# A change to a kernel

A Trainium2 kernel in raw Bass. Each change is traced through the code before it is run; then its result is given, and at the end why.

## The inputs

From the reference program:

~~~python
D_MODEL = 1024
BATCH = 1
SEQ = 512
DEPTH = 1
N_HEADS = 8
HEAD_DIM = 64
ATTN_WIDTH = N_HEADS * HEAD_DIM
MOBA_BLOCK = 256
MOBA_TOPK = 3
Q_CHUNK = 128
POOL_WINDOWS = (2, 4, 8, 16)
N_POOL_GROUPS = len(POOL_WINDOWS)
POOL_WIDTH = D_MODEL // 2
POOL_GROUP_IN = POOL_WIDTH // N_POOL_GROUPS
POOL_GROUP_OUT = D_MODEL // N_POOL_GROUPS
N_BRANCHES = 2
IN_PROJ_WIDTH = 3 * ATTN_WIDTH + POOL_WIDTH + N_BRANCHES * D_MODEL
N_EXPERT_GROUPS = 4
EXPERTS_PER_GROUP = 8
N_EXPERTS = N_EXPERT_GROUPS * EXPERTS_PER_GROUP
TOP_K_INNER = 2
EXPERT_HIDDEN = 256
N_ADA = 6
EPS = 1e-6
kernel_name = "hybrid_moba_pool_hiermoe_adaln"
_drawn_inputs = setup_inputs
def setup_inputs(seed: int = 0) -> dict:
    key = jax.random.key(seed)
    ks = jax.random.split(key, 24)
    f32 = jnp.float32
    L, D = DEPTH, D_MODEL
    def nrm(k, shape, s):
        return jax.random.normal(k, shape, f32) * s
    return {
        "x": nrm(ks[0], (BATCH, SEQ, D), 1.0),
        "c": nrm(ks[1], (BATCH, D), 1.0),
        "w_ada": nrm(ks[2], (L, D, N_ADA * D), 0.5 * D ** -0.5),
        "b_ada": nrm(ks[3], (L, N_ADA * D), 0.01),
        "norm1": 1.0 + nrm(ks[4], (L, D), 0.05),
        "w_in": nrm(ks[5], (L, D, IN_PROJ_WIDTH), D ** -0.5),
        "q_norm": 1.0 + nrm(ks[6], (L, HEAD_DIM), 0.05),
        "k_norm": 1.0 + nrm(ks[7], (L, HEAD_DIM), 0.05),
        "w_attn_up": nrm(ks[8], (L, ATTN_WIDTH, D), ATTN_WIDTH ** -0.5),
        "w_pool": nrm(ks[9], (L, N_POOL_GROUPS, POOL_GROUP_IN, POOL_GROUP_OUT), POOL_GROUP_IN ** -0.5),
        "pool_scale": 1.0 + nrm(ks[10], (L, D), 0.1),
        "w_out": nrm(ks[11], (L, D, D), D ** -0.5),
        "norm2": 1.0 + nrm(ks[12], (L, D), 0.05),
        "w_router_g": nrm(ks[13], (L, D, N_EXPERT_GROUPS), D ** -0.5),
        "b_router_g": nrm(ks[14], (L, N_EXPERT_GROUPS), 0.01),
        "w_router_e": nrm(ks[15], (L, D, N_EXPERTS), D ** -0.5),
        "b_router_e": nrm(ks[16], (L, N_EXPERTS), 0.01),
        "w1": nrm(ks[17], (L, N_EXPERT_GROUPS, EXPERTS_PER_GROUP, D, EXPERT_HIDDEN), D ** -0.5),
        "w3": nrm(ks[18], (L, N_EXPERT_GROUPS, EXPERTS_PER_GROUP, D, EXPERT_HIDDEN), D ** -0.5),
        "w2": nrm(ks[19], (L, N_EXPERT_GROUPS, EXPERTS_PER_GROUP, EXPERT_HIDDEN, D), EXPERT_HIDDEN ** -0.5),
    }
def setup_inputs(seed=0):
    import zlib
    import numpy as np
    out = dict(_drawn_inputs(seed))
    spreads = {}
    factors = {'b_ada': 4.5,
     'norm1': 5.324,
     'q_norm': 8.0,
     'k_norm': 8.0,
     'pool_scale': 3.319,
     'norm2': 3.939,
     'b_router_g': 8.0,
     'b_router_e': 8.0}
    for name, (base, spread) in spreads.items():
        noise = np.random.default_rng([zlib.crc32(name.encode()), seed]).standard_normal(out[name].shape)
        drawn = base * np.exp(spread * noise) if base else spread * noise
        out[name] = __import__('jax').numpy.asarray(drawn.astype(out[name].dtype))
    for name, factor in factors.items():
        out[name] = (out[name] * factor).astype(out[name].dtype)
    return out
~~~

## The kernel

This version passes the check below. Parts that the changes do not touch are left out, as marked.

~~~python
from contextlib import ExitStack
import concourse.bass as bass
from concourse import mybir
F32 = mybir.dt.float32
F32R = mybir.dt.float32r
BF16 = mybir.dt.bfloat16
I32 = mybir.dt.int32
ALU = mybir.AluOpType
ACT = mybir.ActivationFunctionType
AX = mybir.AxisListType
P = 128
T, D = 512, 1024
TT, KT = T // P, D // P
HEADS, HD = 8, 64
# ... lines 15 to 27 left out
CH = 512
# ... lines 29 to 35 left out
def hybrid_trunk(nc, x, c, w_ada, b_ada, norm1, w_in, q_norm, k_norm, w_attn_up, w_pool, pool_scale, w_out,
# ... lines 37 to 39 left out
    ada_v = w_ada.rearrange("l (p k) n -> (l p) k n", k=KT)
    bada_v = b_ada.rearrange("l (j p k) -> (l p) j k", k=KT, p=P)
    win_v = w_in.rearrange("l (k p) n -> (l p) k n", p=P)
# ... lines 43 to 52 left out
    with ctx:
# ... lines 54 to 57 left out
        bank = ctx.enter_context(nc.psum_tensor("bank", [P, 8, CH], F32))
        xs = sb("xs", [P, TT, D])
        hT_at = nc.sbuf_base
        hT = sb("hT", [P, KT, T])
# ... lines 62 to 69 left out
        acc = sb("acc", [P, 2, D])
        probs = sb("probs", [P, 2, 2, CH])
        ident = sb("ident", [P, P])
        ones = sb("ones", [P, P])
# ... lines 74 to 80 left out
        cols = sb("cols", [P, 12, KT])
        ab1 = sb("ab1", [P, 2, KT])
        ab2 = sb("ab2", [P, 2, KT])
        xrel = sb("xrel", [P, 2 * TT])
        xv = sb("xv", [P, 8])
# ... lines 86 to 133 left out
        AR = arena[:, :]
        OU = late[:, 0:8192]
        MG = late[:, 8192:12288]
        mergedT = MG.rearrange("p (k t) -> p k t", k=KT)
        slot = [carve(AR, 0, 4096), OU[:, 0:4096], OU[:, 4096:8192], carve(AR, 4096, 4096),
# ... lines 139 to 145 left out
        qn = carve(AR, 22528, 2, AW)
        PT = carve(AR, 22528, 2, 2, TT, P)
# ... lines 148 to 154 stand in the diff
        h2T = probs[:, :, :, :].rearrange("p a b c -> p (a b c)").rearrange("p (u k t) -> p u k t", u=2, k=KT)
        IDX_GROUPS = [range(0, 2), range(2, 4), range(4, PAIRS)]
# ... lines 157 to 161 left out
        HT = hT[:, :, :].rearrange("p a b -> p (a b)")
        PR = probs[:, :, :, :].rearrange("p a b c -> p (a b c)")
        xg = [HT[:, 0:D], HT[:, D:2 * D]]
        xgT = [carve(HT, 3072, KT, P), carve(HT, 2048, KT, P)]
        xg_of = lambda q: PR[:, D:2 * D] if q == 1 else xg[q % 2]
# ... lines 167 to 169 left out
        for qs, starts in zip(IDX_GROUPS, ([g1b[:, 512 + 128 * t:] for t in range(TT)],
                                           [HT[:, 128 * t:] for t in range(TT)],
                                           [acc[:, 1, :], HT[:, 3072:], g1b[:, :], PR[:, 0:]])):
            e_ = 2 * len(qs)
# ... lines 174 to 180 stand in the diff
        hs = [carve(g1b[:, :], 768, F), carve(g1b[:, :], 512, F)]
# ... lines 182 to 191 left out
        w2s = [[r[:, a + D * ft:a + D * (ft + 1)] for ft in range(FT)]
               for r, a in [(r, 0 if s == 1 else 4096) for s, r in enumerate(ring)] + [(extra, 0)]]
        w2s.append([extra[:, 2 * D:3 * D], PR[:, 0:D]])
# ... lines 195 to 214 left out
        work = worker(RT, 2 * D)
# ... lines 216 to 226 left out
        posf = work(2, TT)
# ... lines 228 to 241 stand in the diff
        def slot_of(k):
            return SLOT[at[k]]
        def turn_of(k):
            return SLOT[:at[k] + 1].count(slot_of(k))
        STEPS = HP * TT
        slot_loaded = [sem(f"slot_loaded{i}") for i in range(5)]
# ... lines 248 to 262 left out
        xT_ready = sem("xT_ready")
        hT_dve = sem("hT_dve")
        hT_act = sem("hT_act")
        ada_used = sem("ada_used")
        ada_rows_done = sem("ada_rows_done")
        ada_rows_out = sem("ada_rows_out")
        ada_cols_done = sem("ada_cols_done")
        ab1_ready = sem("ab1_ready")
        vecs_ready = sem("vecs_ready")
        first_half_loaded = sem("first_half_loaded")
# ... lines 273 to 289 left out
        qk_sq = sem("qk_sq")
# ... lines 291 to 375 left out
        C_, N1, N2, PS, BA = 0, 1, 2, 3, 4
# ... lines 377 to 380 left out
        def overflow_blocks(eng, n, body, before=None, after=None):
# ... lines 382 to 397 left out
        SIDE = ([("g1", 0), ("g1", 1), ("cols", 1)] + [("B", m) for m in range(KT)]
                + [("cols", 0), ("g2", 0), ("g2", 1)] + [("A", m) for m in range(KT)])
# ... lines 400 to 406 stand in the diff
        def drained(eng, u):
            if u < U_V:
                eng.wait_ge(unit_drained_dve, u + 1)
            else:
                eng.wait_ge(unit_drained_act, u - U_V + 1)
        @block.sync
        def _(sp):
            sp.dma_start(cols[:, C_, :], c.rearrange("b (p k) -> (b p) k", k=KT)).then_inc(c_loaded, 16)
            for n, k in enumerate(CHUNKS):
# ... lines 416 to 422 stand in the diff
                        pass
                    elif old[0] == "in":
                        units = 4 * (IN.index(old) + 1)
                        if units <= U_K:
                            sp.wait_ge(unit_done, units)
                        elif units <= U_P:
                            sp.wait_ge(cL_ready, KT * IN.index(old))
                        else:
                            sp.wait_ge(wL_ready, units - U_P)
                    elif old in ADA_NOW:
                        sp.wait_ge(ada_rows_done, ADA_NOW.index(old) + 1)
                    else:
# ... lines 435 to 449 stand in the diff
                else:
# ... lines 451 to 456 stand in the diff
                sp.dma_start(w13[s][:, 1].rearrange("p k f -> p (k f)"), w3_v[e]).then_inc(w13_loaded[s], 16)
            def load13_half(e, s, half):
                n = KT * F // 2
                for w, src in enumerate((w1_v, w3_v)):
                    dst = w13[s][:, w].rearrange("p k f -> p (k f)")[:, n * half:n * (half + 1)]
                    sp.dma_start(dst, src[e][:, n * half:n * (half + 1)]).then_inc(
                        w13_loaded[s] if half else w13_first[s // 2], 16)
            def load2(e, fts=range(FT)):
                s = e % RING2
                if s < RING2 - 1:
                    if s < RING:
                        dst = ring[s][:, 0:2 * D] if s == 1 else ring[s][:, 4096:4096 + 2 * D]
                    else:
                        dst = extra[:, 0:2 * D]
                    sp.dma_start(dst, w2_v[e]).then_inc(w2_loaded[s], 16)
                else:
                    for ft in fts:
                        sp.dma_start(w2s[s][ft], w2_v[e][:, D * ft:D * (ft + 1)]).then_inc(w2_loaded[s], 16)
# ... lines 475 to 526 left out
            def overflow(b):
                e = sp.value_load(xtab[0:1, bass.ds(b, 1)], min_val=0, max_val=E - 1)
                for src, dst in ((w1_v, w13[0][:, 0].rearrange("p k f -> p (k f)")),
                                 (w3_v, w13[0][:, 1].rearrange("p k f -> p (k f)")),
                                 (w2_v, ring[0][:, 4096:4096 + 2 * D])):
                    sp.dma_start(dst, src[bass.ds(e, 1)].rearrange("o p n -> (o p) n")).then_inc(x_loaded_w, 16)
# ... lines 533 to 538 left out
            def overflow_zeros():
                sp.wait_ge(x_zeros, 1)
                sp.dma_start(y2_d.rearrange("(p n) d -> p n d", p=P),
                             ysb[1].unsqueeze(1).broadcast_to([P, 2 * T // P, D])).then_inc(y2_zeroed, 16)
# ... lines 543 to 554 left out
            for n in range(2 * TT):
                t, w = n % TT, slice(CH * (n // TT), CH * (n // TT + 1))
# ... lines 557 to 560 left out
        def _(pe):
            mm = nc.tensor.matmul
            def chunk_here(k):
                pe.wait_ge(slot_loaded[slot_of(k)], 16 * turn_of(k))
            def x_transposes(ks, t):
                for k in ks:
                    last = nc.tensor.transpose(bank[:, k, P * t:P * (t + 1)],
                                               xn[:, t, P * k:P * (k + 1)], ident[:, :])
                last.then_inc(xT_ready, 1)
# ... lines 570 to 582 stand in the diff
                        pe.wait_ge(hT_act if k % 2 else hT_dve, k // 2 + 1)
                    if u == U_K:
                        pe.wait_ge(hL_ready, k + 1)
# ... lines 586 to 592 stand in the diff
                        mm(bank[:, u % 2, :], hH[:, k, m:m + P], cH[:, k, :], start=k == 0, stop=False)
                        mm(bank[:, u % 2, :], hH[:, k, m:m + P], cL[:, k, :], start=False, stop=False)
                        last = mm(bank[:, u % 2, :], hL[:, k, m:m + P], cH[:, k, :], start=False, stop=k == 7)
                        if u == U_V - 1 and k < KT - 1:
                            last.then_inc(cH_used, 1)
                    else:
                        b = u % 2
                        mm(bank[:, b, :], wH[:, b, k, :], hH[:, k, :], start=k == 0, stop=False)
                        mm(bank[:, b, :], wH[:, b, k, :], hL[:, k, :], start=False, stop=False)
                        last = mm(bank[:, b, :], wL[:, b, k, :], hH[:, k, :], start=False, stop=k == 7)
                if h == 1:
                    last.then_inc(unit_done, 1)
# ... lines 605 to 636 left out
            def pv(a):
# ... lines 638 to 643 left out
                q = slice(P * (a % 4), P * (a % 4) + P)
# ... lines 645 to 649 left out
            def side(*k):
                n = side_no[k]
                b = side_bank(n)
                if n > FIRST_A + 1:
# ... lines 654 to 660 stand in the diff
                    last = mm(bank[:, b, :], ones[:, :], acc[:, k[0] == "g2", CH * k[1]:CH * (k[1] + 1)],
                              start=True, stop=True)
                elif k[0] == "B":
                    m = k[1]
                    pe.wait_ge(pooled, m // 2 + 1)
                    if m == 0:
                        pe.wait_ge(late_loaded, 16 * LATE)
                    last = mm(bank[:, b, :], pw[:, m // 2, P * (m % 2):P * (m % 2) + P], pT[:, m // 2, :],
                              start=True, stop=True)
                elif k[0] == "cols":
                    v = k[1]
                    pe.wait_ge(ada_used, 4 if v else 6)
                    for h in range(2):
                        r = 64 * v + 32 * h
                        last = mm(bank[r:r + 32, b, :], ones[:, 0:32], acc[:, v, CH * h:CH * (h + 1)],
                                  start=True, stop=True, tile_position=(0, r))
                else:
                    m = k[1]
                    if m == 0:
                        pe.wait_ge(side_drained, n)
                    pe.wait_ge(aL_ready, HP + m + 1)
                    uH, uL = up_parts(m)
                    for kk in range(HP):
                        mm(bank[:, b, :], uH[:, kk, :], aH[:, kk, :], start=kk == 0, stop=False)
# ... lines 685 to 708 stand in the diff
                for _ in range(count):
# ... lines 710 to 741 stand in the diff
                if 1 <= u <= U_V:
# ... lines 743 to 751 stand in the diff
                if u == U_GA + 1:
                    side("cols", 0)
                if u in (27, 29):
                    side("g2", (u - 27) // 2)
            for m in range(KT):
                side("A", m)
            def project(t, h):
# ... lines 759 to 761 left out
                ts = slice(P * t, P * (t + 1))
# ... lines 763 to 778 left out
            def router(t):
# ... lines 780 to 784 left out
                mm(o, ones[0:1, :], br[:, :], start=False, stop=True).then_inc(logits_ready, 1)
# ... lines 786 to 1014 left out
        def _(act):
            sc = nc.scalar
            act.dma_start(vecs[0:KT, :], norm1.rearrange("b (k p) -> (b k) p", p=P)).then_inc(small_loaded, 16)
            act.dma_start(vecs[KT:32, :], b_ada.rearrange("l (k p) -> (l k) p", p=P)[0:32 - KT]).then_inc(small_loaded, 16)
            act.dma_start(cols[:, N2, :], norm2.rearrange("b (p k) -> (b p) k", k=KT)).then_inc(small_loaded, 16)
            act.dma_start(cols[:, BA:BA + 6, :], bada_v).then_inc(small_loaded, 16)
            for h in range(2):
                r = slice(HD * h, HD * (h + 1))
# ... lines 1023 to 1025 left out
            sc.activation(cth, cols[:, C_, :], ACT.Tanh, scale=0.5).then_inc(cact_ready, 1)
            for t in range(TT):
# ... lines 1028 to 1034 stand in the diff
            def attend_exp(a):
                n = P * (a % TT + 1)
# ... lines 1037 to 1039 left out
                for h in range(2):
                    sc.activation(probs[:, a % 2, h, 0:n], bank[:, 2 + h, 0:n], ACT.Exp,
# ... lines 1042 to 1054 left out
            def weights_high(u):
                k = IN[u // 4]
                if u < U_P + 2:
                    act.wait_ge(ada_used, 4)
                else:
                    act.wait_ge(unit_done, u - 1)
                act.wait_ge(slot_loaded[slot_of(k)], 16 * turn_of(k))
                sc.copy(wH[:, u % 2], unit_weights(u)).then_inc(wH_ready, 1)
            def up_high(m):
# ... lines 1064 to 1067 left out
                if m == 0:
                    act.wait_ge(slot_loaded[slot_of(("up",))], 16 * turn_of(("up",)))
                wu = slot[slot_of(("up",))].rearrange("p (k n) -> p k n", k=HP)
                uH, _ = up_parts(m)
                sc.copy(uH, wu[:, :, P * m:P * (m + 1)]).then_inc(aH_ready, 1)
            for u in range(UNITS):
# ... lines 1074 to 1076 left out
                if u in (1, U_V - 1):
                    c_ = 1 if u == 1 else 2
                    act.wait_ge(slot_loaded[slot_of(IN[c_])], 16 * turn_of(IN[c_]))
                    if c_ == 1:
                        act.wait_ge(xT_ready, 12)
                    w = slot[slot_of(IN[c_])].rearrange("p (k n) -> p k n", k=KT)
                    for k in range(KT):
# ... lines 1084 to 1087 left out
                        sc.copy(cH[:, k, :], w[:, k, :]).then_inc(cH_ready, 1)
                if u == 2:
                    act.wait_ge(hT_dve, 4)
                    act.wait_ge(ada_rows_done, 4)
                    for k in range(KT):
                        sc.copy(hH[:, k, :], hT[:, k, :]).then_inc(hH_ready, 1)
# ... lines 1094 to 1101 left out
                if u == 0:
                    act.dma_start(g1b[:, :], b_ada[0, 2 * D:3 * D].partition_broadcast(P)).then_inc(g_bias_loaded, 16)
                    act.dma_start(g2b[:, :], b_ada[0, 5 * D:6 * D].partition_broadcast(P)).then_inc(g_bias_loaded, 16)
# ... lines 1105 to 1111 stand in the diff
                    sc.copy(pT[:, u - U_P, :], bank[:, u % 2, :]).then_inc(unit_drained_act, 1)
                else:
# ... lines 1114 to 1119 left out
                    sc.activation(sg[:, to, :], bank[:, u % 2, :], ACT.Tanh, scale=0.5).then_inc(unit_drained_act, 1)
                if 0 <= a - 2 < STEPS:
                    attend_out(a - 2)
                if a - 2 == STEPS - 1:
                    act.wait_ge(attn_drained, STEPS)
                    for kk in range(HP):
                        sc.copy(aH[:, kk, :], attnT[:, kk, :]).then_inc(aH_ready, 1)
            def out_weights_high(h, ks):
                k_ = ("out", h)
                act.wait_ge(slot_loaded[slot_of(k_)], 16 * turn_of(k_))
                w = slot[slot_of(k_)].rearrange("p (k n) -> p k n", k=KT)
                for k in ks:
                    sc.copy(w_out_high(h, k), w[:, k, :]).then_inc(oH_ready, 1)
            def merged_high(m):
                act.wait_ge(side_drained, side_no[("A", m)] + 1)
                sc.copy(mH[:, m, :], mergedT[:, m, :]).then_inc(mH_ready, 1)
# ... lines 1136 to 1171 left out
            sc.activation(gexp, gdif, ACT.Exp).then_inc(exp_out, 1)
            act.wait_ge(exp_in, 2)
            sc.activation(edif, edif, ACT.Exp).then_inc(exp_out, 1)
            def modulate_gathered(q):
# ... lines 1176 to 1179 left out
                for k in range(KT // 2, KT):
# ... lines 1181 to 1184 left out
                    src = bank[:, 1, P * (k % 4):P * (k % 4 + 1)] if q else first_bank(k)
# ... lines 1186 to 1188 left out
            def hidden_tanh(q):
# ... lines 1190 to 1192 left out
                sc.activation(hs[q % 2], bank[:, 2 + q % 2, 0:F], ACT.Tanh, scale=0.5).then_inc(th_ready, 1)
# ... lines 1194 to 1213 left out
            def y_high(i, h):
                w = slice(CH * h, CH * (h + 1))
                act.wait_ge(*((y_drained, STORED + 1) if i == 0 else (y_last, h + 1)))
                sc.copy(yHL[:, i, 0, w], ysb[(STORED + i) % 3][:, w]).then_inc(yH_ready, 1)
# ... lines 1218 to 1228 left out
            def overflow(b):
                act.wait_ge(x_ab, b + 1)
                sc.copy(absb[:, 0, :], bank[:, 2, :]).then_inc(x_ab_drained, 1)
# ... lines 1232 to 1236 left out
        def _(dve):
            v = nc.vector
            count = [0]
            def link(ins):
                count[0] += 1
                ins.then_inc(chain, 1)
                dve.wait_ge(chain, count[0])
            def ada(i, steps=range(4)):
# ... lines 1245 to 1248 left out
                if steps[0] == 0:
                    dve.wait_ge(slot_loaded[slot_of(k)], 16 * turn_of(k))
                    if half == 0 and part == 4:
                        dve.wait_ge(side_done, 2)
                    if half == 0 and part == 5:
                        dve.wait_ge(side_done, side_no[("cols", 1)] + 1)
                for kk in steps:
# ... lines 1256 to 1258 left out
                    else:
                        ins = v.scalar_tensor_tensor(out=acc[:, b, :], in0=w[:, kk, :], scalar=cc,
                                                     in1=acc[:, b, :], op0=ALU.mult, op1=ALU.add)
                    if kk < 3:
                        link(ins)
                if steps[-1] == 3:
                    ins.then_inc(ada_used, 1)
                    dve.wait_ge(ada_used, i + 1)
            v.memset(PR[:, 1024:1280], 0.0)
            dve.wait_ge(cact_ready, 1)
            link(v.scalar_tensor_tensor(out=cols[:, C_, :], in0=cth, scalar=1.0, in1=cols[:, C_, :],
                                        op0=ALU.add, op1=ALU.mult))
            link(v.tensor_scalar(c32[:, :, 0], cols[:, C_, :], 0.5, None, ALU.mult))
# ... lines 1272 to 1277 stand in the diff
            for t in range(TT):
# ... lines 1279 to 1281 left out
            def norm_cols(src, nrow, dst, jb_scale, jb_shift, done):
                link(v.tensor_tensor(dst[:, 1, :], src[:, 8:16], cols[:, BA + jb_shift, :], ALU.add))
                link(v.tensor_tensor(dst[:, 0, :], src[:, 0:8], cols[:, BA + jb_scale, :], ALU.add))
                v.scalar_tensor_tensor(out=dst[:, 0, :], in0=dst[:, 0, :], scalar=1.0, in1=cols[:, nrow, :],
                                       op0=ALU.add, op1=ALU.mult).then_inc(done, 1)
# ... lines 1287 to 1307 stand in the diff
                    dve.wait_ge(cH_ready, KT * (i - 1) + k + 1)
# ... lines 1309 to 1314 left out
            def qk_norm(u):
                b = u % 2
                dve.wait_ge(qk_sq, u + 1)
                v.tensor_reduce(ss[:, b, 0, :], sqbuf.rearrange("p (h d) -> p h d", h=HEADS), AX.X,
# ... lines 1319 to 1322 left out
            def qk_scale(u):
                b = u % 2
                dve.wait_ge(qk_rstd, u + 1)
# ... lines 1326 to 1332 stand in the diff
                dve.wait_ge(qkT_ready, u + 1)
                dst = (qT if u < 4 else kT)[:, :, P * (u % 4):P * (u % 4 + 1)]
                g = qkg[:, 0:1] if u < 4 else qkg[:, 1:2]
                v.tensor_scalar(dst, bank[:, 4 + u % 2, :].rearrange("p (j q) -> p j q", j=HP), g, None,
# ... lines 1337 to 1353 left out
            def side(*k):
                n = side_no[k]
                b = side_bank(n)
                dve.wait_ge(side_done, n + 1)
                if k[0] in ("g1", "g2"):
                    g = (g1b if k[0] == "g1" else g2b)[:, CH * k[1]:CH * (k[1] + 1)]
                    dve.wait_ge(g_bias_loaded, 32)
                    v.tensor_tensor(g, bank[:, b, :], g, ALU.add).then_inc(side_drained, 1)
                elif k[0] == "cols":
                    r = slice(64 * k[1], 64 * (k[1] + 1))
                    v.tensor_copy(mod_rows[r], bank[r, b, :]).then_inc(side_drained, 1)
                elif k[0] == "B":
                    m = k[1]
                    if m == 0:
                        dve.wait_ge(xT_ready, 12)
                        dve.wait_ge(late_loaded, 16 * LATE)
                        link(v.tensor_scalar(cols[:, PS, :], cols[:, PS, :], 0.5, None, ALU.mult))
                    dve.wait_ge(unit_drained_act, U_GP - U_V + m + 1)
                    link(v.tensor_scalar(mergedT[:, m, :], bank[:, b, :], cols[:, PS, m:m + 1], None, ALU.mult))
                    v.scalar_tensor_tensor(out=mergedT[:, m, :], in0=sg[:, m % 2, :], scalar=1.0,
                                           in1=mergedT[:, m, :], op0=ALU.add, op1=ALU.mult).then_inc(side_drained, 1)
                else:
                    m = k[1]
                    dve.wait_ge(unit_drained_act, U_GA - U_V + m + 1)
                    link(v.scalar_tensor_tensor(out=sg[:, m, :], in0=sg[:, m, :], scalar=1.0, in1=bank[:, b, :],
                                                op0=ALU.add, op1=ALU.mult))
                    v.scalar_tensor_tensor(out=mergedT[:, m, :], in0=sg[:, m, :], scalar=0.5, in1=mergedT[:, m, :],
                                           op0=ALU.mult, op1=ALU.add).then_inc(side_drained, 1)
            def rows_low(ks):
                for k in ks:
                    if k < KT - 1:
                        dve.wait_ge(hT_used, k + 1)
                    else:
                        dve.wait_ge(unit_done, U_K)
                    dve.wait_ge(hH_ready, k + 1)
# ... lines 1389 to 1396 stand in the diff
                if u == U_K - 1:
# ... lines 1398 to 1404 left out
                if u < U_V:
                    qk_norm(u)
                    if u in ADA_STEPS:
                        ada(*ADA_STEPS[u])
                    if u == U_K - 2:
                        rows_low(range(0, 4))
                    if u == U_V - 2:
                        chunk_low(2, range(0, 4))
# ... lines 1413 to 1421 stand in the diff
                    norm_cols(mod_cols.rearrange("p v k -> p (v k)"), N2, ab2, 4, 3, ab2_ready)
                if U_GP + 2 <= u <= U_GA + 1:
                    side("B", u - 2 - U_GP)
                if u == U_GA + 2:
                    side("cols", 0)
                if u in (28, 30):
                    side("g2", (u - 28) // 2)
# ... lines 1429 to 1432 left out
                for steps in ADA_AT.get(u, ()):
                    ada(*steps)
# ... lines 1435 to 1564 left out
            def modulate_gathered(q):
# ... lines 1566 to 1569 left out
                for k in range(KT // 2):
                    if q == 0 and k % 2 == 0:
                        dve.wait_ge(x0_done, k // 2 + 1)
                    src = bank[:, k // 4, P * (k % 4):P * (k % 4 + 1)] if q else first_bank(k)
# ... lines 1574 to 1717 left out
            def overflow(b):
# ... lines 1719 to 1723 left out
                v.tensor_scalar(xbase[:, :], xbase[:, :], float(SLOTS), None, ALU.add).then_inc(x_steps, 1)
# ... lines 1725 to 1727 left out
                v.tensor_copy(xv[r, 0:3], bank[r, 0, 0:3]).then_inc(x_steps, 1)
                dve.wait_ge(x_steps, 8 * b + 3)
                v.tensor_tensor(xv[r, 3:4], xv[r, 0:1], xv[r, 1:2], ALU.add).then_inc(x_steps, 1)
# ... lines 1731 to 1737 left out
                v.tensor_copy(gidxx[r, :], xv[r, 5:6]).then_inc(x_steps, 1)
# ... lines 1739 to 1741 left out
                v.tensor_copy(xv[r, 6:7], xv[r, 5:6]).then_inc(x_idx, 1)
# ... lines 1743 to 1764 left out
            def overflow_rows():
                dve.wait_ge(out_ready, 2 * TT)
                dve.wait_ge(y2_loaded, 16 * TT)
                for t in range(TT):
                    add_stored(t)
                    v.tensor_copy(xv[:, 7:8], xbase[:, :]).then_inc(x_added, 1)
            overflow_blocks(dve, counts[0], overflow, overflow_zeros, overflow_rows)
        @block.gpsimd
        def _(pool):
            g = nc.gpsimd
            count = [0]
            def link(ins):
                count[0] += 1
                ins.then_inc(pool_link, 1)
                pool.wait_ge(pool_link, count[0])
# ... lines 1780 to 1786 left out
            fill_diagonal(fold[:, :], 0, SLOTS)
# ... lines 1788 to 1796 stand in the diff
            g.affine_select(out=lowb[:, :], in_=onesb[:, :], compare_op=ALU.is_gt, fill=0.0, base=0,
# ... lines 1798 to 1815 left out
            g.memset(gidxx[:, :], 2 * OUT_OF_BOUNDS)
# ... lines 1817 to 1823 stand in the diff
            pool.dma_start(wr[:, :, NG:NG + E], w_router_e.rearrange("l (p k) n -> (l p) k n", k=KT)).then_inc(late_loaded, 16)
            pool.dma_start(br[:, 0:NG], b_router_g).then_inc(late_loaded, 16)
            pool.dma_start(br[:, NG:NG + E], b_router_e).then_inc(late_loaded, 16)
            for u in range(U_V):
                pool.wait_ge(qk_var, u + 1)
# ... lines 1829 to 1835 stand in the diff
                src, s, b = pT[:, gi, :], 1, 0
                while s < w:
                    dst = ptmp[b]
                    g.tensor_copy(dst[:, 0:s], src[:, 0:s])
                    link(g.tensor_tensor(dst[:, s:T], src[:, s:T], src[:, 0:T - s], ALU.add))
                    src, s, b = dst, 2 * s, 1 - b
                g.tensor_tensor(src[:, 0:w - 1], src[:, 0:w - 1], recip[:, 0:w - 1], ALU.mult)
                link(g.tensor_scalar(src[:, w - 1:T], src[:, w - 1:T], 1.0 / w, None, ALU.mult))
                g.tensor_tensor(pT[:, gi, :], src, pT[:, gi, :], ALU.subtract).then_inc(pooled, 1)
                pool.wait_ge(pooled, gi + 1)
            link(g.memset(zeros, 0.0))
            pool.dma_start(y_d.rearrange("(p n) (h d) -> p (n h) d", p=P, h=2),
                           zeros.unsqueeze(1).broadcast_to([P, 4 * T // P, CH])).then_inc(y_zeroed, 16)
            pool.wait_ge(side_drained, side_no[("cols", 0)] + 1)
# ... lines 1850 to 1852 left out
            for kk in range(HP):
                pool.wait_ge(aH_ready, kk + 1)
# ... lines 1855 to 1924 left out
~~~

## The check

Each version is built for the chip and then run in the instruction-level simulator with its race detector on. The run must end, and the outputs must be finite and agree with the reference within bounds. A version can fail by a data race, a semaphore race, a deadlock, NaN or inf, wrong values, a read of memory that it has not written, or a refusal by the build. The simulator fills memory that was never written with NaN and refuses most reads of bytes that still belong to an earlier tile.

## Change 1, to the kernel above

~~~diff
--- before.py
+++ after.py
@@ -148,7 +148,7 @@
         pw = sg[:, 2:4, :].rearrange("p a (b n) -> p (a b) n", b=2)
         ptmp = [sg[:, 4, :], sg[:, 5, :]]
         zeros = sg[:, 6, :]
-        rows = [acc[:, v, 0:CH] for v in range(2)]
+        rows = [acc[:, n % 2, CH * (n // 2):CH * (n // 2 + 1)] for n in range(4)]
         sqbuf = probs[:, 0, 0, :]
         xn = MG.rearrange("p (t d) -> p t d", t=TT)
         xn2 = hT[:, :, :].rearrange("p a b -> p (a b)").rearrange("p (t d) -> p t d", t=TT)
@@ -174,7 +174,6 @@
             place.append([b[:, 0:e_ * SLOTS // 2].bitcast(BF16).rearrange("p (e s) -> p e s", e=e_) for b in starts])
         c32 = carve(PR, 1024, KT, 32)
         vecs = PR[0:32, 1280:1280 + P]
-        halves = xv[:, 6:8]
         mod_rows = route[:, 0:CH]
         mod_cols = cols[:, 10:12, :]
         absb = carve(PR, 0, 2, CH)
@@ -228,14 +227,14 @@
         xcmp = carve(wr[:, :, :].rearrange("p k n -> p (k n)"), 0, E // 2, MAXB)
         xem = wr[:, :, :].rearrange("p k n -> p (k n)")[:, 0:TT * E].rearrange("p (t e) -> p t e", t=TT)
         ysb = [carve(PR, 1024, D), carve(RT, 0, D), carve(RT, D, D)]
-        CHUNKS = [("ada", 1, 0), ("ada", 1, 1), ("ada", 0, 0), ("ada", 0, 1), ("in", 0), ("in", 1), ("ada", 2, 0),
+        CHUNKS = [("ada", 1, 0), ("ada", 0, 0), ("in", 0), ("ada", 1, 1), ("ada", 0, 1), ("in", 1), ("ada", 2, 0),
                   ("ada", 2, 1), ("in", 2), ("ada", 3, 0), ("ada", 3, 1), ("in", 3), ("ada", 4, 0), ("in", 6),
                   ("ada", 4, 1), ("in", 7), ("ada", 5, 0), ("in", 4), ("ada", 5, 1), ("in", 5), ("up",),
                   ("out", 0), ("out", 1)]
-        SLOT = [0, 1, 2, 3, 0, 1, 2, 4, 0, 2, 4, 1, 0, 0, 1, 1, 0, 0, 1, 1, 0, 1, 2]
+        SLOT = [1, 2, 4, 0, 3, 1, 2, 0, 4, 2, 0, 1, 4, 0, 1, 1, 0, 0, 1, 1, 0, 1, 2]
         at = {k: n for n, k in enumerate(CHUNKS)}
-        ADA_NOW = CHUNKS[:4]
-        ADA = [k for k in CHUNKS[4:] if k[0] == "ada"]
+        ADA_NOW = [k for k in CHUNKS[:5] if k[0] == "ada"]
+        ADA = [k for k in CHUNKS[5:] if k[0] == "ada"]
         IN = [k for k in CHUNKS if k[0] == "in"]
         UNITS = 4 * len(IN)
         U_K, U_V, U_P, U_GP, U_GA = 4, 8, 12, 16, 24
@@ -400,7 +399,11 @@
         side_no = {k: n for n, k in enumerate(SIDE)}
         FIRST_A = side_no[("A", 0)]
         def side_bank(n):
+            if n == 1:
+                return 6
             return 7 if n < FIRST_A or (n - FIRST_A) % 2 == 0 else 6
+        def unit_bank(u):
+            return u if u < U_K else u % 2
         def unit_weights(u):
             w = slot[slot_of(IN[u // 4])].rearrange("p (k n) -> p k n", k=KT)
             return w[:, :, P * (u % 4):P * (u % 4 + 1)]
@@ -416,7 +419,7 @@
                 if n == 1:
                     for t in range(TT):
                         sp.dma_start(xs[:, t, :], x_v[t]).then_inc(x_loaded[t], 16)
-                if n >= 4:
+                if n >= 5:
                     before = [m for m in range(n) if SLOT[m] == SLOT[n]]
                     old = CHUNKS[before[-1]] if before else None
                     if old is None:
@@ -435,15 +438,19 @@
                         sp.wait_ge(ada_used, ADA.index(old) + 1)
                 if k == ("out", 1):
                     sp.wait_ge(side_done, len(SIDE))
-                if k[0] == "ada":
+                if k in ADA_NOW:
+                    a = D * k[1] + CH * k[2]
+                    src = ada_v[:, :, a:a + CH]
+                    dst = slot[SLOT[n]].rearrange("p (k n) -> p k n", k=KT)
+                elif k[0] == "ada":
                     src = ada_v[:, 4 * k[2]:4 * k[2] + 4, D * k[1]:D * (k[1] + 1)]
                     dst = slot[SLOT[n]].rearrange("p (k n) -> p k n", k=4)
-                    if k == ADA_NOW[-1]:
-                        sp.dma_start(dst[:, 0:2], src[:, 0:2]).then_inc(first_half_loaded, 16)
-                        dst, src = dst[:, 2:4], src[:, 2:4]
                 elif k[0] == "in":
                     src = win_v[:, :, CH * k[1]:CH * (k[1] + 1)]
                     dst = slot[SLOT[n]].rearrange("p (k n) -> p k n", k=KT)
+                    if k == IN[0]:
+                        sp.dma_start(dst[:, 0:KT // 2], src[:, 0:KT // 2]).then_inc(first_half_loaded, 16)
+                        continue
                 elif k[0] == "up":
                     src = wup_v
                     dst = slot[SLOT[n]].rearrange("p (k n) -> p k n", k=HP)
@@ -451,6 +458,10 @@
                     src = wout_v[:, :, CH * k[1]:CH * (k[1] + 1)]
                     dst = slot[SLOT[n]].rearrange("p (k n) -> p k n", k=KT)
                 sp.dma_start(dst, src).then_inc(slot_loaded[SLOT[n]], 16)
+                if k == ADA_NOW[-1]:
+                    n0 = at[IN[0]]
+                    sp.dma_start(slot[SLOT[n0]].rearrange("p (k n) -> p k n", k=KT)[:, KT // 2:KT],
+                                 win_v[:, KT // 2:KT, 0:CH]).then_inc(slot_loaded[SLOT[n0]], 16)
             sp.wait_ge(side_drained, len(SIDE))
             def load13(e, s):
                 sp.dma_start(w13[s][:, 0].rearrange("p k f -> p (k f)"), w1_v[e]).then_inc(w13_loaded[s], 16)
@@ -570,13 +581,14 @@
             def unit_half(u, h):
                 ch = IN[u // 4]
                 w = slot[slot_of(ch)].rearrange("p (k n) -> p k n", k=KT)
-                if h == 0:
+                if u == 0 and h == 0:
+                    pe.wait_ge(first_half_loaded, 16)
+                elif u == 0:
+                    chunk_here(ch)
+                elif u >= U_K and h == 0:
                     if u >= U_P:
                         pe.wait_ge(wL_ready, u - U_P + 1)
-                    elif u == 0:
-                        chunk_here(ch)
-                    if u >= 2:
-                        drained(pe, u - 2)
+                    drained(pe, u - 2)
                 m = P * (u % 4)
                 for k in range(4 * h, 4 * h + 4):
                     if u == 0:
@@ -586,7 +598,7 @@
                     if u in (U_K, U_V):
                         pe.wait_ge(cL_ready, KT * (u // 4 - 1) + k + 1)
                     if u < U_K:
-                        last = mm(bank[:, u % 2, :], hT[:, k, m:m + P], w[:, k, :], start=k == 0, stop=k == 7)
+                        last = mm(bank[:, unit_bank(u), :], hT[:, k, m:m + P], w[:, k, :], start=k == 0, stop=k == 7)
                         if u == U_K - 1 and k < KT - 1:
                             last.then_inc(hT_used, 1)
                     elif u < U_P:
@@ -654,7 +666,7 @@
                     pe.wait_ge(side_drained, n - 1)
                 elif n == FIRST_A + 1:
                     pe.wait_ge(attn_drained, STEPS)
-                elif n > 0:
+                elif n > 1:
                     pe.wait_ge(side_drained, n)
                 if k[0] in ("g1", "g2"):
                     pe.wait_ge(ada_used, 2 if k[0] == "g1" else 8)
@@ -685,24 +697,19 @@
                         mm(bank[:, b, :], uH[:, kk, :], aL[:, kk, :], start=False, stop=False)
                         last = mm(bank[:, b, :], uL[:, kk, :], aH[:, kk, :], start=False, stop=kk == HP - 1)
                 last.then_inc(side_done, 1)
-            def ada_rows(v, part_half):
-                n = 2 * v + part_half
-                w = slot[n].rearrange("p (k n) -> p k n", k=4)
-                for kk in range(4):
-                    if n == 3 and kk == 0:
-                        pe.wait_ge(first_half_loaded, 16)
-                    elif n < 3 or kk == 2:
-                        pe.wait_ge(slot_loaded[n], 16)
-                    k = 4 * part_half + kk
-                    for h in range(2):
-                        r = 64 * h + 32 * (k % 2)
-                        last = mm(bank[r:r + 32, 7, :], c32[:, k, :], w[:, kk, CH * h:CH * (h + 1)],
-                                  start=k < 2, stop=k >= KT - 2, tile_position=(0, r))
+            def ada_rows(n):
+                w = slot[slot_of(ADA_NOW[n])].rearrange("p (k n) -> p k n", k=KT)
+                chunk_here(ADA_NOW[n])
+                for k in range(KT):
+                    r = 32 * (k % 4)
+                    last = mm(bank[r:r + 32, 7, :], c32[:, k, :], w[:, k, :],
+                              start=k < 4, stop=k >= KT - 4, tile_position=(0, r))
                 last.then_inc(ada_rows_done, 1)
-            def ada_columns(v):
-                pe.wait_ge(ada_rows_out, v + 1)
+            def ada_columns(n):
+                pe.wait_ge(ada_rows_out, n + 1)
+                c = 8 * (n % 2) + 4 * (n // 2)
                 for m in range(KT // 2):
-                    last = mm(bank[:, 6, 8 * v + m:8 * v + KT:KT // 2], rows[v][:, P * m:P * (m + 1)], halves,
+                    last = mm(bank[:, 6, c + m:c + m + 1], rows[n][:, P * m:P * (m + 1)], ones[:, 0:1],
                               start=True, stop=True)
                 last.then_inc(ada_cols_done, 1)
             def keep_warm(count, b, first=0, n=CH):
@@ -710,32 +717,38 @@
                     mm(bank[:, b, first:first + n], ident[:, :], g2b[:, 0:n] if n > P else ones[:, 0:n],
                        start=True, stop=True)
             pe.wait_ge(c_silu, 1)
-            ada_rows(0, 0)
+            ada_rows(0)
             pe.wait_ge(consts_ready, 1)
             keep_warm(16, 6, P, P)
+            ada_columns(0)
             for t in range(TT):
                 pe.wait_ge(xn_ready, t + 1)
                 x_transposes(range(6), t)
             pe.wait_ge(small_loaded, 16 * SMALL)
             mm(bank[:, 6, 16:48], vecs, ident[0:32, 0:32], start=True, stop=True).then_inc(vecs_ready, 1)
-            ada_rows(0, 1)
-            ada_columns(0)
-            ada_rows(1, 0)
-            pe.wait_ge(ab1_ready, 1)
-            keep_warm(12, 6, P, P)
-            ada_rows(1, 1)
-            keep_warm(3, 6, P, P)
+            ada_rows(1)
+            keep_warm(6, 6, P, P)
             ada_columns(1)
+            keep_warm(8, 6, P, P)
+            unit_half(0, 0)
+            ada_rows(2)
+            unit_half(1, 0)
+            ada_columns(2)
+            ada_rows(3)
+            unit_half(2, 0)
+            ada_columns(3)
             for t in range(TT):
                 x_transposes([7], t)
-            pe.wait_ge(ab1_ready, 2)
+            unit_half(3, 0)
+            pe.wait_ge(ab1_ready, 4)
             for t in range(TT):
                 x_transposes([6], t)
             for u in range(UNITS):
                 a = u - U_P
                 if 0 <= a < STEPS:
                     scores(a)
-                unit_half(u, 0)
+                if u >= U_K:
+                    unit_half(u, 0)
                 if 0 <= a - 1 < STEPS:
                     prob_transposes(a - 1)
                 unit_half(u, 1)
@@ -743,9 +756,10 @@
                     qk_transposes(u - 1)
                 if 0 <= a - 2 < STEPS:
                     pv(a - 2)
-                if u in (6, 8):
-                    side("g1", u // 2 - 3)
-                if u == 11:
+                if u == 10:
+                    side("g1", 0)
+                    side("g1", 1)
+                if u == 12:
                     side("cols", 1)
                 if U_GP + 1 <= u <= U_GA:
                     side("B", u - 1 - U_GP)
@@ -1028,7 +1042,7 @@
                 act.wait_ge(x_loaded[t], 16)
                 sc.activation(xn[:, t, :], xs[:, t, :], ACT.Square, accum_out=st[:, t:t + 1]).then_inc(x_sq, 1)
             for k in range(1, KT, 2):
-                act.wait_ge(ab1_ready, 2)
+                act.wait_ge(ab1_ready, 2 if k < 4 else 4)
                 act.wait_ge(xT_ready, 4 if k < 6 else 8)
                 sc.activation(hT[:, k, :], bank[:, k, :], ACT.Identity, bias=ab1[:, 1, k:k + 1],
                               scale=ab1[:, 0, k:k + 1]).then_inc(hT_act, 1)
@@ -1105,7 +1119,7 @@
                 if u < U_V:
                     if u >= 1:
                         act.wait_ge(qk_var, u)
-                    sc.activation(sqbuf, bank[:, u % 2, :], ACT.Square).then_inc(qk_sq, 1)
+                    sc.activation(sqbuf, bank[:, unit_bank(u), :], ACT.Square).then_inc(qk_sq, 1)
                 elif u < U_P:
                     sc.copy(vt[:, u - U_V, :], bank[:, u % 2, :]).then_inc(unit_drained_act, 1)
                 elif u < U_GP:
@@ -1272,6 +1286,8 @@
             ins = v.tensor_scalar(cols[:, C_, :], cols[:, C_, :], 0.5, None, ALU.mult)
             ins.then_inc(c_silu, 1)
             dve.wait_ge(c_silu, 1)
+            dve.wait_ge(ada_rows_done, 1)
+            v.tensor_copy(rows[0], bank[:, 7, :]).then_inc(ada_rows_out, 1)
             dve.wait_ge(x_sq, TT)
             v.tensor_scalar(st[:, 4:8], st[:, 0:4], 1.0 / D, EPS, ALU.mult, ALU.add).then_inc(x_var, 1)
             dve.wait_ge(x_rstd, 1)
@@ -1287,21 +1303,34 @@
             dve.wait_ge(vecs_ready, 1)
             v.tensor_copy(cols[:, N1, :], bank[:, 6, 16:24])
             link(v.tensor_copy(cols[:, BA:BA + 2, :], bank[:, 6, 24:40].rearrange("p (v k) -> p v k", v=2)))
-            def row_parts(v_):
-                dve.wait_ge(ada_rows_done, 2 * v_ + 2)
-                v.tensor_copy(rows[v_], bank[:, 7, :]).then_inc(ada_rows_out, 1)
-                dve.wait_ge(ada_cols_done, v_ + 1)
-            row_parts(0)
-            link(v.tensor_tensor(ab1[:, 0, :], bank[:, 6, 0:8], cols[:, BA + 1, :], ALU.add))
-            v.scalar_tensor_tensor(out=ab1[:, 0, :], in0=ab1[:, 0, :], scalar=1.0, in1=cols[:, N1, :],
-                                   op0=ALU.add, op1=ALU.mult).then_inc(ab1_ready, 1)
+            def row_parts(n):
+                dve.wait_ge(ada_rows_done, n + 1)
+                v.tensor_copy(rows[n], bank[:, 7, :]).then_inc(ada_rows_out, 1)
+            def scales(n):
+                w = slice(4 * (n // 2), 4 * (n // 2 + 1))
+                dve.wait_ge(ada_cols_done, n + 1)
+                if n % 2 == 0:
+                    link(v.tensor_tensor(ab1[:, 0, w], bank[:, 6, w], cols[:, BA + 1, w], ALU.add))
+                    v.scalar_tensor_tensor(out=ab1[:, 0, w], in0=ab1[:, 0, w], scalar=1.0, in1=cols[:, N1, w],
+                                           op0=ALU.add, op1=ALU.mult).then_inc(ab1_ready, 1)
+                else:
+                    v.tensor_tensor(ab1[:, 1, w], bank[:, 6, 8 + w.start:8 + w.stop], cols[:, BA, w],
+                                    ALU.add).then_inc(ab1_ready, 1)
+            def modulated(ks, ready):
+                dve.wait_ge(ab1_ready, ready)
+                for k in ks:
+                    dve.wait_ge(xT_ready, 4 if k < 6 else 12)
+                    v.tensor_scalar(hT[:, k, :], bank[:, k, :], ab1[:, 0, k:k + 1], ab1[:, 1, k:k + 1],
+                                    ALU.mult, ALU.add).then_inc(hT_dve, 1)
+            scales(0)
             row_parts(1)
-            v.tensor_tensor(ab1[:, 1, :], bank[:, 6, 8:16], cols[:, BA, :], ALU.add).then_inc(ab1_ready, 1)
-            dve.wait_ge(ab1_ready, 2)
-            for k in range(0, KT, 2):
-                dve.wait_ge(xT_ready, 4 if k < 6 else 12)
-                v.tensor_scalar(hT[:, k, :], bank[:, k, :], ab1[:, 0, k:k + 1], ab1[:, 1, k:k + 1],
-                                ALU.mult, ALU.add).then_inc(hT_dve, 1)
+            scales(1)
+            modulated((0, 2), 2)
+            row_parts(2)
+            scales(2)
+            row_parts(3)
+            scales(3)
+            modulated((4, 6), 4)
             def chunk_low(i, ks):
                 w = slot[slot_of(IN[i])].rearrange("p (k n) -> p k n", k=KT)
                 for k in ks:
@@ -1326,7 +1355,7 @@
                 if u >= 2:
                     dve.wait_ge(qkT_ready, u - 1)
                 v.tensor_tensor(qn[:, b, :].rearrange("p (h d) -> p h d", h=HEADS),
-                                bank[:, u % 2, :].rearrange("p (h d) -> p h d", h=HEADS),
+                                bank[:, unit_bank(u), :].rearrange("p (h d) -> p h d", h=HEADS),
                                 ss[:, b, 1, :].unsqueeze(2).broadcast_to([P, HEADS, HD]),
                                 ALU.mult).then_inc(unit_drained_dve, 1)
             def qk_gain(u):
@@ -1389,8 +1418,9 @@
                     v.tensor_tensor(hL[:, k, :], hT[:, k, :], hH[:, k, :].bitcast(F32),
                                     ALU.subtract).then_inc(hL_ready, 1)
             early, later = range(0, 2), range(2, 4)
-            ADA_STEPS = {1: (0, early), 3: (0, later), 4: (1, early), 5: (1, later), 7: (2, early)}
-            ADA_AT = {8: [(2, later), (3, early)], 9: [(3, later)], 10: [(4, early)], 11: [(4, later)], 16: [(5, early)],
+            ADA_STEPS = {4: (0, early), 5: (0, later)}
+            ADA_AT = {8: [(1, early), (1, later)], 9: [(2, early), (2, later)], 10: [(3, early), (3, later)],
+                      11: [(4, early)], 12: [(4, later)], 16: [(5, early)],
                       17: [(5, later)], 20: [(6, early)], 21: [(6, later)], 24: [(7, early)], 25: [(7, later)]}
             for u in range(UNITS):
                 a = u - U_P
@@ -1413,9 +1443,10 @@
                     qk_scale(u)
                 if u in (0, 1):
                     chunk_low(1, range(4 * u, 4 * u + 4))
-                if u in (7, 9):
-                    side("g1", u // 2 - 3)
-                if u == 12:
+                if u == 11:
+                    side("g1", 0)
+                    side("g1", 1)
+                if u == 13:
                     side("cols", 1)
                 if u == UNITS - 1:
                     dve.wait_ge(mod_moved, 32)
@@ -1788,9 +1819,6 @@
             fill_diagonal(fold[:, :], -SLOTS, SLOTS)
             g.memset(ones[:, :], 1.0)
             link(g.memset(onesb[:, :], 1.0))
-            for h in range(2):
-                for i in range(2):
-                    link(g.memset(halves[64 * i:64 * (i + 1), h:h + 1], float(h == i)))
             link(g.memset(maskb[:, :], 0.0))
             g.affine_select(out=maskb[:, :], in_=maskb[:, :], compare_op=ALU.is_ge, fill=NEG, base=0,
                             pattern=[[-1, P]], channel_multiplier=1)
@@ -1817,7 +1845,7 @@
             g.memset(sidxx[:, :], 2 * OUT_OF_BOUNDS).then_inc(consts_ready, 1)
             pool.wait_ge(x_var, 1)
             g.tensor_tensor(st[:, 12:16], st[:, 4:8], nhalf[:, 0:4], ALU.pow).then_inc(x_rstd, 1)
-            pool.wait_ge(slot_loaded[0], 32)
+            pool.wait_ge(slot_loaded[1], 32)
             pool.dma_start(cols[:, PS, :], pool_scale.rearrange("b (m p) -> (b p) m", p=P),
                            allow_slow_non_contiguous=True).then_inc(late_loaded, 16)
             pool.dma_start(wr[:, :, 0:NG], w_router_g.rearrange("l (p k) n -> (l p) k n", k=KT)).then_inc(late_loaded, 16)
@@ -1829,7 +1857,7 @@
                 if u >= 2:
                     pool.wait_ge(unit_drained_dve, u - 1)
                 g.tensor_tensor(ss[:, u % 2, 1, :], ss[:, u % 2, 0, :], nhalf[:, :], ALU.pow).then_inc(qk_rstd, 1)
-            pool.wait_ge(ada_used, 4)
+            pool.wait_ge(ada_used, 5)
             pool.dma_start(pw, w_pool.rearrange("l g c n -> (l c) g n")).then_inc(late_loaded, 16)
             for gi, w in enumerate(WINDOWS):
                 pool.wait_ge(unit_drained_act, U_P - U_V + gi + 1)
~~~

### Trace

1. The hunks in order.
 - `rows`: four [P, 512] pieces of `acc`, in place of two. `halves` is dropped.
 - `CHUNKS`, `SLOT`, `ADA_NOW`, `ADA`: new load order and slots.
 - `side_bank(1)` is 6; `unit_bank(u)` puts units 0..3 in banks 0..3.
 - SP: the wait threshold becomes `n >= 5`, early ada chunks are [P, 8, 512] column halves, and `("in", 0)` is split between `first_half_loaded` and `slot_loaded`.
 - PE `unit_half`: new waits, and no drain wait for u = 2, 3.
 - PE `side`: the drain wait starts at n > 1.
 - PE `ada_rows`, `ada_columns` and the prologue: new order, banks 6 and 7, `ab1_ready` up to 4.
 - `g1` and `cols` sides move to u = 10 and 12.
 - ACT: `ab1_ready` 2 or 4; Square reads `unit_bank(u)`.
 - DVE: `rows[0]` is copied early; `row_parts`, `scales`, `modulated`; qk scale bank; `ADA_STEPS`, `ADA_AT`; sides at 11 and 13.
 - Pool: `halves` fill removed, waits `slot_loaded[1]` 32 and `ada_used` 5.

2. Values of the modulation. `ADA_NOW` is (1,0), (0,0), (1,1), (0,1). For n=0, k=0..7 goes to quadrant 32*(k%4), with start for k<4 and stop for k>=4. Each quadrant gets its own `start` and one accumulation. `c32` has its value only in column 0, so each quadrant has one live row and 31 zero rows. A sum over 128 partitions with `ones[:, 0:1]` therefore gives the total. The column base `c = 8 * (n % 2) + 4 * (n // 2)` is 0, 8, 4, 12, and `scales` reads 0:4, 8:12, 4:8, 12:16. The numbers agree, with scale against `BA + 1` and shift against `BA`. `ones` is written before `consts_ready`, for which PE waits before `ada_columns(0)`.

3. `rows` pieces: n=0 is acc[:,0,0:512], n=1 acc[:,1,0:512], n=2 acc[:,0,512:], n=3 acc[:,1,512:]. All are disjoint. The first `ada(...)` writing `acc` now comes at u=4 on DVE, after `scales(3)` waited for `ada_cols_done` 4. That closes the reuse.

4. Loads. `("in", 0)` is n=2 in slot 4. Its first half raises `first_half_loaded`, and its second half raises `slot_loaded[4]` to 16 after n=4. PE `unit_half(0, 0)` waits for the first and `unit_half(0, 1)` calls `chunk_here`, with turn 1 meaning 16. n=5 (slot 1) replaces (1,0) after `ada_rows_done` 1. A middle trip, n=12 in slot 4, has old `IN[2]`, 12 units, waiting `cL_ready` 16. n=14 in slot 1 has old `IN[3]`, waiting `wL_ready` 4. No cycle shows here.

5. Unit banks. Does unit 0 overwrite transposes in bank 0? Its k=0 matmul waits `hT_dve` 1, which is the drain of bank 0. k=1..3 wait for `hT_act` 1, `hT_dve` 2 and `hT_act` 2, so banks 1, 2 and 3 are drained before `unit_half(1, 0)`, `(2, 0)` and `(3, 0)`. Unit 4 uses bank 0 after `drained(pe, 2)`, and unit 5 bank 1 after `drained(pe, 3)`. Halves left open stay in separate banks, so no `start` clears another's bits.

6. Deadlock in the prologue? PE `unit_half(0, 0)` needs `hT_dve` 2 and `hT_act` 2. Those need `ab1_ready` 2 and `xT_ready` 4, which follow `ada_columns(1)` and the six-bank transposes, both earlier on PE. `ada_rows_out` 3 comes after `modulated((0, 2), 2)`, and bank 7 is free by then. `ab1_ready` 4 follows `ada_columns(3)`. The order moves forward.

7. Bank 7. Each `ada_rows(n+1)` follows `ada_columns(n)`, which waited `ada_rows_out` n+1, so DVE has finished its copy. `x_transposes([7], t)` follows `ada_columns(3)`. Ordered.

8. Bank 6. Up to the bank 6 transposes the readers are DVE: the copies of 16:24 and 24:40 after `vecs_ready`, then `scales(n)`. Up to there the writers are PE: the `vecs` matmul, `ada_columns`, and `keep_warm(..., 6, P, P)` into columns 128:256. Before the change, PE had `pe.wait_ge(ab1_ready, 1)` before `keep_warm(12, 6, P, P)`, and the removed block took that wait with it. What holds the new calls? After the `vecs` matmul PE runs `ada_rows(1)`, waiting only for `chunk_here`, then `keep_warm(6, 6, P, P)`. DVE meanwhile reads bank 6 for `cols[:, N1, :]`, `cols[:, BA:BA + 2, :]` and `scales(0)`. No semaphore runs from those reads to PE before these six matmuls; `ada_rows_out` 2 is waited for only later, in `ada_columns(1)`.

9. The second call. `ada_columns(1)` raises `ada_cols_done` to 2, and PE at once issues `keep_warm(8, 6, P, P)`. DVE is released by the same value and runs `v.tensor_tensor(ab1[:, 1, w], bank[:, 6, 8 + w.start:8 + w.stop], ...)`. Columns 8:12 against 128:256 are different bytes, but it is the same bank and the same quadrants. The Trainium skill's PSUM page states that a TensorE write with a VectorE read of one bank and quadrant collides even at disjoint columns, and that guarding must be by bank. PE waits for nothing from DVE between the two; its next relevant wait is `hT_dve` in `unit_half(0, 0)`, after the eight matmuls. The accesses are unordered on every schedule, and here the timing makes them meet.

10. Could `scales(2)` collide too? After `ada_columns(2)` PE runs `ada_rows(3)` and `unit_half(2, 0)`, in banks 7 and 2, then `ada_columns(3)` after `ada_rows_out` 4, which follows `scales(2)` on DVE. That closes. `scales(3)` is closed by `pe.wait_ge(ab1_ready, 4)` before the bank 6 transposes.

11. Sides. g1 half 0 is in bank 7 and half 1 in bank 6, so the missing wait at n=1 is harmless; n=2 waits `side_drained` 2. `ada` for part 4 (u=11) waits `side_done` 2, raised by PE at u=10. Part 5 (u=16) waits 3, raised at u=12. `weights_high` still waits `ada_used` 4, now reached at DVE u=10; the lines placing its calls and `wH` are left out.

12. Values, semaphore counts and early load order hold on the printed lines. The fault expected first is the unordered PE write and DVE read in PSUM bank 6 around both new `keep_warm` calls. It arises in the prologue, before any later slot question can matter. The forecast is a race report for a bank conflict.

Verdict before the run: it fails with a data race (chance of passing: 14 in 100).

### Result

The version failed with a data race.

~~~text
PsumBankConflict: PSUM bank conflict (core 0): DVE READ(bank) and the earlier PE WRITE(bank) both use PSUM bank 6, partitions 0-31, and nothing orders them: the earlier instruction is PE instruction #64 and engine DVE is only synchronized with PE instructions through #53.
Prior Instruction I-419 :  PE Matmult out=[dt.float32@bank_set+3200:[[4096, 128], [1, 128]]] in=[dt.float32@ones_set:[[128, 128], [1, 128]], dt.float32@ident_set:[[128, 128], [1, 128]]] start_tensor_calc=True stop_tensor_calc=True tile_size=(128, 128) tile_position=(0, 0) 
Current Instruction I-3788 : DVE TensorCopy wait:S[vecs_ready]>=1 out=[dt.float32@cols_set+8:[[96, 128], [1, 8]]] in=[dt.float32@bank_set+3088:[[4096, 128], [1, 8]]] 
~~~

## Trying a fix

Step 8 found this race: PE #64, at `bank` offset 3200, is the third matmul of `keep_warm(6, 6, P, P)`; #53 is the `vecs` matmul. DVE reads offset 3088 for `cols[:, N1, :]`. Step 9's second call needs ordering too: `ab1_ready` 1 and 2 close the reads.

~~~diff
--- before.py
+++ after.py
@@ -728,6 +728,8 @@
             mm(bank[:, 6, 16:48], vecs, ident[0:32, 0:32], start=True, stop=True).then_inc(vecs_ready, 1)
             ada_rows(1)
+            pe.wait_ge(ab1_ready, 1)
             keep_warm(6, 6, P, P)
             ada_columns(1)
+            pe.wait_ge(ab1_ready, 2)
             keep_warm(8, 6, P, P)
             unit_half(0, 0)
~~~

`ab1_ready` 1 follows both `vecs` copies and `scales(0)`, and 2 follows `scales(1)`, so DVE is out of bank 6 before each call. Value 1 needs only `ada_columns(0)` and `vecs_ready`, value 2 only `ada_columns(1)`, all earlier on PE, so no cycle forms. The main risk is a second fault hidden behind the first, such as slot 4 holding `("ada", 4, 0)` over a region whose carve is left out. Chance of passing: 84 in 100.

The patched version passed the check.

The run confirms both orders together, not each wait alone; it was not made on a chip. This cures the fault and keeps both filler calls. The overlap of each call with DVE's bank 6 reads is given up. The forecast's "needs only" is too narrow: before value 1, DVE also waits for `x_sq` and `x_rstd`, and value 2 also needs `ada_rows(1)`. None of these waits for later PE work.

## Why change 1 failed

The bytes are disjoint, but the rule that decides the case is that accesses by two engines are guarded by bank and quadrant; it comes from the Trainium skill's PSUM page. Before the change, `pe.wait_ge(ab1_ready, 1)` before `keep_warm(12, 6, P, P)` held the filler until DVE's copies and scale reads were done.

On a chip. The page records `PSUM_COLLISION` and wrong read data for a TensorE write beside a VectorE read, even at disjoint columns. This kernel was not run on a chip.

The trace in hindsight. Step 8 decided it: it found the missing order for exactly the pair in the message. Step 9's second race, between `keep_warm(8, 6, P, P)` and the read of columns 8:12 in `scales(1)`, follows from the code but was not shown by a run, since the check stopped earlier. The patched version orders that pair as well. The closing words of step 9, "here the timing makes them meet", rest on no printed time; the message reports only that nothing orders the accesses.

Step 11 is false in "Part 5 (u=16)": `("ada", 5, 0)` is index 6 of `ADA`, and `ADA_AT` starts index 6 at u=20; u=16 starts index 5, `("ada", 4, 1)`. The threshold of 3 is right. Step 11 also leaves the placing of the `weights_high` calls to left-out lines.

The patched version's pass agrees with the closures in steps 4 to 7 and 10.

To carry over. When a change moves or adds filler matmuls in a PSUM bank that VectorE or ScalarE also reads or writes, check that every such access to the same bank and quadrant is ordered either before or after the filler, even where the columns are disjoint. A wait removed with a rewritten block may have been that guard.
